# A change to a kernel

A Trainium2 kernel in Tile for eight cores. Each change is traced through the code before it is run; then its result is given, and at the end why.

## The inputs

From the reference program:

~~~python
D_MODEL = 2048
BATCH = 1
SEQ = 256
DEPTH = 2
N_A_LAYERS = DEPTH // 2
N_B_LAYERS = DEPTH - N_A_LAYERS
CONV_WIDTH = 31
HEAD_DIM = 128
N_HEADS = D_MODEL // HEAD_DIM
N_KV_HEADS = 4
GROUP = N_HEADS // N_KV_HEADS
WINDOWS = (128, 512, 2048)
DILATIONS = (1, 4, 16)
BLOCK = 128
PAD_UNIT = math.lcm(*DILATIONS) * BLOCK
ROPE_THETA = 500000.0
ROT_DIM = HEAD_DIM // 4
D_FF = 4 * D_MODEL
NORM_EPS = 1e-6
LN_EPS = 1e-5
kernel_name = "yoco_conformer_dilated_hybrid"
_drawn_inputs = setup_float32
def setup_float32(seed: int = 0) -> dict:
    key = jax.random.key(0)
    ks = jax.random.split(key, 20)
    D = D_MODEL
    f32 = jnp.float32
    def nrm(k, shape, scale):
        return jax.random.normal(k, shape, f32) * scale
    return {
        "x": nrm(ks[0], (BATCH, SEQ, D), 1.0),
        "norm_mix": 1.0 + nrm(ks[1], (DEPTH, D), 0.01),
        "norm_mlp": 1.0 + nrm(ks[2], (DEPTH, D), 0.01),
        "conv_w_in": nrm(ks[3], (N_A_LAYERS, D, 2 * D), D ** -0.5),
        "conv_b_in": nrm(ks[4], (N_A_LAYERS, 2 * D), 0.02),
        "conv_w_dw": nrm(ks[5], (N_A_LAYERS, CONV_WIDTH, D), CONV_WIDTH ** -0.5),
        "conv_b_dw": nrm(ks[6], (N_A_LAYERS, D), 0.02),
        "conv_ln_g": 1.0 + nrm(ks[7], (N_A_LAYERS, D), 0.01),
        "conv_ln_b": nrm(ks[8], (N_A_LAYERS, D), 0.02),
        "conv_w_out": nrm(ks[9], (N_A_LAYERS, D, D), D ** -0.5),
        "conv_b_out": nrm(ks[10], (N_A_LAYERS, D), 0.02),
        "kv_norm": 1.0 + nrm(ks[11], (D,), 0.01),
        "w_kv": nrm(ks[12], (D, 2 * N_KV_HEADS * HEAD_DIM), D ** -0.5),
        "attn_w_q": nrm(ks[13], (N_B_LAYERS, D, N_HEADS * HEAD_DIM), D ** -0.5),
        "attn_w_o": nrm(ks[14], (N_B_LAYERS, N_HEADS * HEAD_DIM, D), (N_HEADS * HEAD_DIM) ** -0.5),
        "mlp_w_in": nrm(ks[15], (DEPTH, D, D_FF), D ** -0.5),
        "mlp_w_out": nrm(ks[16], (DEPTH, D_FF, D), D_FF ** -0.5),
        "final_norm": 1.0 + nrm(ks[17], (D,), 0.01),
    }
def setup_float32(seed=0):
    import zlib
    import numpy as np
    out = dict(_drawn_inputs(seed))
    spreads = {}
    factors = {'norm_mix': 8.0,
     'norm_mlp': 5.094,
     'conv_b_in': 4.06,
     'conv_ln_g': 7.894,
     'conv_ln_b': 4.591,
     'conv_b_out': 2.69,
     'kv_norm': 34.566,
     'final_norm': 32.13,
     'conv_b_dw': 4.216}
    for name, (base, spread) in spreads.items():
        noise = np.random.default_rng([zlib.crc32(name.encode()), seed]).standard_normal(out[name].shape)
        drawn = base * np.exp(spread * noise) if base else spread * noise
        out[name] = __import__('jax').numpy.asarray(drawn.astype(out[name].dtype))
    for name, factor in factors.items():
        out[name] = (out[name] * factor).astype(out[name].dtype)
    return out
def setup_inputs():
    return {k: jnp.asarray(v).astype(jnp.bfloat16) for k, v in setup_float32(0).items()}
~~~

## The kernel

This version passes the check below.

~~~python
import math
import numpy as np
import concourse.bass as bass
from concourse import mybir
BF = mybir.dt.bfloat16
F16 = mybir.dt.float16
F32 = mybir.dt.float32
I32 = mybir.dt.int32
ACT = mybir.ActivationFunctionType
OP = mybir.AluOpType
AX = mybir.AxisListType
ALL = ("core_a", "core_b", "hbm")
EPS = 1e-6
LN_EPS = 1e-5
SYNC = mybir.DependencyInfo(mybir.DependencyClass.Sync, mybir.DependencyReason.DATA)
def input_shard_spec():
    return {
        "conv_w_dw": (None, None, ALL),
        "conv_b_dw": (None, ALL),
        "conv_ln_g": (None, ALL),
        "conv_ln_b": (None, ALL),
        "conv_w_out": (None, None, ALL),
        "conv_b_out": (None, ALL),
        "norm_mlp": (None, ALL),
        "final_norm": (ALL,),
        "attn_w_q": (None, None, ALL),
        "attn_w_o": (None, None, ALL),
        "mlp_w_in": (None, None, ALL),
        "mlp_w_out": (None, ALL, None),
    }
def _bf16(a):
    import ml_dtypes
    return a.astype(ml_dtypes.bfloat16)
def _mask_table():
    q = np.arange(256)
    d = q[:, None] - q[None, :]
    cnt = ((d >= 0) & (d <= 128)).astype(np.float64)
    cnt += ((d >= 0) & (d % 4 == 0)) + 0.0
    cnt += ((d >= 0) & (d % 16 == 0)) + 0.0
    add = np.where(cnt > 0, np.log(np.maximum(cnt, 1)) * math.sqrt(128.0), -1e30).astype(np.float32)
    t = np.zeros((128, 384), np.float32)
    t[:, 0:128] = add[0:128, 0:128]
    t[:, 128:384] = add[128:256, :]
    hi = _bf16(t)
    lo = _bf16(np.where(t < -1e29, 0.0, t - hi.astype(np.float32)))
    return np.concatenate([hi, lo], axis=1)
def _rope_table():
    t = np.zeros((128, 128), np.float32)
    inv = 500000.0 ** (-np.arange(0, 32, 2, dtype=np.float32) / 32)
    ang = np.arange(256, dtype=np.float32)[:, None] * inv[None, :].astype(np.float32)
    c, s = np.cos(ang), np.sin(ang)
    for h in range(2):
        ch, sh = c[128 * h: 128 * h + 128], s[128 * h: 128 * h + 128]
        t[:, 64 * h: 64 * h + 64] = np.concatenate([ch, ch, -sh, sh], axis=1)
    return t
def kernel(tc, ins, outs):
    nc = tc.nc
    G = [list(range(8))]
    out = outs[0]
    PE = mybir.EngineType.PE
    pid = nc.partition_id()
    from contextlib import ExitStack
    with ExitStack() as st:
        cp = st.enter_context(tc.sbuf_pool(name="const", bufs=1))
        wp = st.enter_context(tc.sbuf_pool(name="wts", bufs=1))
        mp = st.enter_context(tc.sbuf_pool(name="mlpw", bufs=3))
        rp = st.enter_context(tc.sbuf_pool(name="recv", bufs=1))
        kp = st.enter_context(tc.sbuf_pool(name="work", bufs=2))
        pm = st.enter_context(tc.psum_pool(name="pm", bufs=5))
        pt = st.enter_context(tc.psum_pool(name="pt", bufs=3))
        st.enter_context(tc.manual_schedule())
        window = []
        def load(dst, src_):
            i = nc.sync.dma_start(out=dst, in_=src_)
            window.append(i)
            depth = 4 if len(window) <= 12 else 6
            if len(window) > depth:
                tc.add_manual_dep(i.ins, window[-1 - depth].ins.name, SYNC, reason="pace the weight loads")
        def rows(v, n):
            return v.rearrange("(t p) -> t p", p=128)
        early = mp.tile([128, 16384], BF, name="mw", tag="mw")
        xs = [early[:, 2048 * h: 2048 * h + 2048] for h in range(2)]
        xT = early[:, 4096:8192].bitcast(F16).rearrange("p (k t) -> p k t", k=16)
        def load_x(h):
            for c in range(2):
                if (h, c) == (0, 1):
                    nc.gpsimd.dma_start(out=xs[0][:, 1024:2048], in_=ins["x"][0, 0:128, 1024:2048])
                    continue
                load(xs[h][:, 1024 * c: 1024 * c + 1024], ins["x"][0, 128 * h: 128 * h + 128, 1024 * c: 1024 * c + 1024])
        load_x(0)
        wci = wp.tile([128, 16, 2, 256], BF, name="wci", tag="wci")
        src = ins["conv_w_in"][0, :, :].rearrange("(k p) (two r c) -> p k two r c", p=128, two=2, r=8)
        for q in range(4):
            for two in (1, 0):
                load(wci[:, 4 * q: 4 * q + 4, two, :], src[:, 4 * q: 4 * q + 4, two, bass.ds(pid, 1), :])
        load_x(1)
        xown = cp.tile([128, 2, 256], BF, name="xown")
        load(xown[:], ins["x"][0, :, :].rearrange("(h p) c -> p h c", p=128)[:, :, bass.ds(pid * 256, 256)])
        def load_cols(w, ap):
            for k in range(0, 16, 2):
                load(w[:, k: k + 2, :], ap[128 * k: 128 * k + 256, :].rearrange("(k p) c -> p k c", p=128))
        def load_in(l):
            w = mp.tile([128, 16, 1024], BF, name="mw", tag="mw")
            for c in range(4):
                for k in range(0, 16, 2):
                    load(w[:, k: k + 2, 256 * c: 256 * c + 256],
                         ins["mlp_w_in"][l, 128 * k: 128 * k + 256, 256 * c: 256 * c + 256].rearrange("(k p) c -> p k c", p=128))
            return w
        def load_out(l):
            w = mp.tile([128, 8, 2048], BF, name="mw", tag="mw")
            for k in range(8):
                for c in range(4):
                    load(w[:, k, 512 * c: 512 * c + 512], ins["mlp_w_out"][l, 128 * k: 128 * k + 128, 512 * c: 512 * c + 512])
            return w
        wco = wp.tile([128, 16, 256], BF, name="wco", tag="wco")
        load_cols(wco, ins["conv_w_out"][0, :, :])
        win0 = load_in(0)
        wout0 = load_out(0)
        cmask = nc.inline_tensor(_mask_table(), name="cmask")
        msk = cp.tile([128, 768], BF, name="msk")
        load(msk[:], cmask[:, :])
        crope = nc.inline_tensor(_rope_table(), name="crope")
        rope = cp.tile([128, 128], F32, name="rope")
        load(rope[:], crope[:, :])
        blank = early[:, 12288:12800]
        nc.vector.memset(blank, 0.0)
        warm_bank = pt.tile([128, 512], F32, name="warm", tag="ptr")
        def warm(n, cols=512):
            for _ in range(n):
                nc.tensor.matmul(warm_bank[:, 0:cols], lhsT=blank[:, 0:128], rhs=blank[:, 0:cols], start=True, stop=True)
        warm(8)
        cid = nc.inline_tensor(_bf16(np.eye(128, dtype=np.float32)), name="cid")
        idb = cp.tile([128, 128], BF, name="idb")
        nc.scalar.dma_start(out=idb[:], in_=cid[:, :])
        nc.scalar.preload_act_table(ACT.Sigmoid)
        colsA = cp.tile([16, 128], BF, name="colsA")
        nc.scalar.dma_start(out=colsA[:], in_=rows(ins["norm_mix"][0, :], 16))
        dwr = cp.tile([32, 256], BF, name="dwr")
        nc.vector.memset(dwr[:], 0.0)
        nc.scalar.dma_start(out=dwr[0:31, :], in_=ins["conv_w_dw"][0, :, :])
        colsB = cp.tile([16, 128], BF, name="colsB")
        nc.vector.memset(colsB[:], 0.0)
        nc.gpsimd.dma_start(out=colsB[4:6, :], in_=rows(ins["conv_ln_g"][0, :], 2))
        nc.gpsimd.dma_start(out=colsB[6:8, :], in_=rows(ins["conv_ln_b"][0, :], 2))
        nc.gpsimd.dma_start(out=colsB[8:10, :], in_=rows(ins["norm_mlp"][0, :], 2))
        nc.gpsimd.dma_start(out=colsB[10:12, :], in_=rows(ins["norm_mlp"][1, :], 2))
        nc.gpsimd.dma_start(
            out=colsB[0:4, :],
            in_=ins["conv_b_in"][0, :].rearrange("(two r t p) -> r two t p", two=2, r=8, p=128)[bass.ds(pid, 1), :, :, :])
        brow = cp.tile([1, 2, 256], BF, name="brow")
        nc.gpsimd.dma_start(out=brow[0:1, 0, :], in_=ins["conv_b_dw"][0:1, :])
        nc.gpsimd.dma_start(out=brow[0:1, 1, :], in_=ins["conv_b_out"][0:1, :])
        idh = cp.tile([128, 128], F16, name="idh")
        nc.vector.tensor_copy(out=idh[:], in_=idb[:])
        idf = cp.tile([128, 128], F32, name="idf")
        nc.vector.tensor_copy(out=idf[:], in_=idb[:])
        eps = cp.tile([128, 1], F32, name="eps")
        nc.vector.memset(eps[:], EPS)
        ones = cp.tile([1, 128], BF, name="ones")
        nc.vector.memset(ones[:], 1.0)
        u = cp.tile([128, 2, 288], F16, name="u")
        nc.vector.memset(u[:, :, 0:32], 0.0)
        recv_tiles = []
        def recv(shape, name, dt=F16):
            t = rp.tile(shape, dt, name=name)
            recv_tiles.append(t)
            return t
        yr = [[[recv([128, 8, 128], f"yr{b}{h}{t}") for t in range(2)] for h in range(2)] for b in range(2)]
        art = [[recv([128, 2, 8, 64], f"ar{h}{t}") for t in range(2)] for h in range(2)]
        ar = [[art[h][c // 2][:, c % 2, :, :] for c in range(4)] for h in range(2)]
        orr = [[art[h][t][:].rearrange("p c r f -> p (c r f)").rearrange("p (r a) -> p r a", r=8) for t in range(2)] for h in range(2)]
        sr = [[recv([128, 8, 4 if i == 0 else 3 if (h, i) == (1, 4) else 2], f"sr{h}_{i}", F32) for i in range(5)] for h in range(2)]
        res = [cp.tile([128, 256], F32, name=f"res{h}") for h in range(2)]
        NS = 60
        cc = st.enter_context(tc.collective(replica_groups=G, shared_outs=[t[:] for t in recv_tiles], sems=NS))
        nsem = [0]
        def allgather(dst, src_):
            s = cc.sems[nsem[0]]
            nsem[0] += 1
            inc = cc.remote_dma_broadcast_einops(dst, src_, remote_sem=s, repeat="R p a -> S p R a")
            cc.wait_inc(s, inc, acquire=[dst])
        def allgather2(dst, src_, dst2, src2):
            s = cc.sems[nsem[0]]
            nsem[0] += 1
            inc = cc.remote_dma_broadcast_einops(dst, src_, remote_sem=s, repeat="R p a -> S p R a")
            inc += cc.remote_dma_broadcast_einops(dst2, src2, remote_sem=s, repeat="R p a -> S p R a")
            cc.wait_inc(s, inc, acquire=[dst, dst2])
        def alltoall(dst, src_):
            s = cc.sems[nsem[0]]
            nsem[0] += 1
            inc = cc.remote_dma_broadcast_einops(dst, src_, remote_sem=s, rearrange="R p S f -> S p R f")
            cc.wait_inc(s, inc, acquire=[dst])
        def mm(o, l, r, a, b):
            nc.tensor.matmul(o, lhsT=l, rhs=r, start=a, stop=b)
        def inv_sqrt(w, between=None):
            y = kp.tile([128, 1], F32, name="nwt")
            t = kp.tile([128, 1], F32, name="nwt2")
            nc.vector.tensor_scalar(out=y[:].bitcast(I32), in0=w[:].bitcast(I32), scalar1=-0.5,
                                    scalar2=float(0x5F3759DF - 2 ** 30), op0=OP.mult, op1=OP.add)
            between and between()
            for c in (3.0, 12.0):
                nc.vector.scalar_tensor_tensor(out=t[:], in0=w[:], scalar=y[:], in1=y[:], op0=OP.mult, op1=OP.mult)
                between and between()
                nc.vector.scalar_tensor_tensor(out=y[:], in0=t[:], scalar=c, in1=y[:], op0=OP.add, op1=OP.mult)
                between and between()
            return y
        def rms16(sum_ap, between=None):
            w = kp.tile([128, 1], F32, name="rstd")
            nc.vector.tensor_scalar(out=w[:], in0=sum_ap, scalar1=-1.0 / 2048, scalar2=EPS, op0=OP.mult, op1=OP.subtract)
            between and between()
            return inv_sqrt(w, between)
        scale = [None, None]
        def set_scale(h, n16):
            s = cp.tile([128, 2], F32, name=f"scale{h}", tag=f"scale{h}", bufs=3)
            nc.vector.tensor_scalar(out=s[:, 0:1], in0=n16[:], scalar1=0.0625, scalar2=1.0, op0=OP.mult, op1=OP.min)
            nc.vector.reciprocal(out=s[:, 1:2], in_=s[:, 0:1])
            scale[h] = s
        def row_of(col):
            p = pt.tile([128, 128], F32, name="prow", tag="ptr")
            mm(p[:], col.broadcast_to([128, 128]), idf[:], True, True)
            r = kp.tile([128, 128], F32, name="rowb", bufs=3)
            nc.scalar.activation(out=r[:], in_=p[:], func=ACT.Copy)
            return r
        def cols_of(raw, n, name):
            p = pt.tile([128, n], BF, name="pcol", tag="ptr")
            nc.tensor.transpose(p[:], raw[:], idb[0:n, 0:n])
            c = cp.tile([128, n], F32, name=name)
            nc.vector.tensor_copy(out=c[:], in_=p[:])
            return c
        gx = cols_of(colsA, 16, "gx")
        dwc = cp.tile([128, 2, 32], F32, name="dwc")
        diag = wp.tile([128, 2, 31, 128], BF, name="diag", tag="diag")
        def diags(t, taps, eng="v"):
            for tap in taps:
                o, col = diag[:, t, tap, :], dwc[:, t, tap: tap + 1]
                if eng == "a":
                    nc.scalar.activation(out=o, in_=idb[:], func=ACT.Copy, scale=col)
                else:
                    e = nc.vector if eng == "v" else nc.gpsimd
                    e.tensor_scalar(out=o, in0=idb[:], scalar1=col, scalar2=None, op0=OP.mult)
        def transpose_x(h, k):
            p = pt.tile([128, 4, 128], BF, name="ptx", tag="ptr")
            for j in range(4):
                nc.tensor.transpose(p[:, j, :], xs[h][:, 128 * (k + j): 128 * (k + j) + 128], idb[:])
            for j in range(4):
                dst, col = xT[:, k + j, 128 * h: 128 * h + 128], gx[:, k + j: k + j + 1]
                if k % 8:
                    nc.scalar.activation(out=dst, in_=p[:, j, :], func=ACT.Copy, scale=col)
                else:
                    nc.vector.tensor_scalar(out=dst, in0=p[:, j, :], scalar1=col, scalar2=None, op0=OP.mult)
        def x_square(h):
            ssx = kp.tile([128, 2], F32, name="ssx")
            for c in range(2):
                sqx = early[:, 8192 + 2048 * h + 1024 * c: 9216 + 2048 * h + 1024 * c]
                nc.scalar.activation(out=sqx, in_=xs[h][:, 1024 * c: 1024 * c + 1024], func=ACT.Square,
                                     scale=1.0 / math.sqrt(2048.0), accum_out=ssx[:, c: c + 1])
            return ssx
        rx_steps, rxs = {}, {}
        def x_rstd_steps(h, ssx):
            w = kp.tile([128, 1], F32, name="rstd")
            nc.vector.scalar_tensor_tensor(out=w[:], in0=ssx[:, 0:1], scalar=-1.0, in1=ssx[:, 1:2], op0=OP.mult, op1=OP.subtract)
            yield
            nc.vector.tensor_scalar(out=w[:], in0=w[:], scalar1=EPS, scalar2=None, op0=OP.subtract)
            yield
            y = kp.tile([128, 1], F32, name="nwt")
            t = kp.tile([128, 1], F32, name="nwt2")
            nc.vector.tensor_scalar(out=y[:].bitcast(I32), in0=w[:].bitcast(I32), scalar1=-0.5,
                                    scalar2=float(0x5F3759DF - 2 ** 30), op0=OP.mult, op1=OP.add)
            yield
            for c in (3.0, 12.0):
                nc.vector.scalar_tensor_tensor(out=t[:], in0=w[:], scalar=y[:], in1=y[:], op0=OP.mult, op1=OP.mult)
                yield
                nc.vector.scalar_tensor_tensor(out=y[:], in0=t[:], scalar=c, in1=y[:], op0=OP.add, op1=OP.mult)
                yield
            rxs[h] = kp.tile([128, 1], F32, name="ratio")
            nc.vector.tensor_scalar(out=rxs[h][:], in0=y[:], scalar1=0.0625, scalar2=None, op0=OP.mult)
            yield
            set_scale(h, y)
            yield
        KORD = list(range(0, 16, 2)) + list(range(1, 16, 2))
        SC = 1.0 / math.sqrt(128.0)
        kT = cp.tile([128, 256], F16, name="kT")
        vv = cp.tile([128, 2, 128], F16, name="vv")
        def ktile(buf, k):
            return buf[k % 2][:, k // 2, :]
        def glu(h, t, pa, pg, row):
            g = kp.tile([128, 128], F32, name="gl", tag="gl", bufs=6)
            nc.vector.tensor_tensor(out=g[:], in0=pg, in1=row[:], op=OP.mult)
            nc.scalar.activation(out=g[:], in_=g[:], func=ACT.Sigmoid, bias=cb[:, 2 + t: 3 + t])
            a = kp.tile([128, 128], F32, name="al", tag="gl", bufs=6)
            nc.vector.tensor_tensor(out=a[:], in0=pa, in1=row[:], op=OP.mult)
            return lambda: nc.vector.scalar_tensor_tensor(out=u[:, t, 32 + 128 * h: 160 + 128 * h], in0=a[:], scalar=cb[:, t: t + 1],
                                                          in1=g[:], op0=OP.add, op1=OP.mult)
        def norm_scale(h, t):
            y = kp.tile([128, 128], F16, name="y16", bufs=3)
            nc.vector.tensor_scalar(out=y[:], in0=res[h][:, 128 * t: 128 * t + 128], scalar1=scale[h][:, 0:1], scalar2=None, op0=OP.mult)
            return y
        def norm_pay(y, t, gain):
            q = pt.tile([128, 128], F16, name="ptr", tag="ptr")
            nc.tensor.transpose(q[:], y[:], idh[:])
            pay = kp.tile([128, 128], F16, name="pay", tag="pay", bufs=4)
            if gain is None:
                nc.vector.tensor_copy(out=pay[:], in_=q[:])
            else:
                nc.vector.tensor_scalar(out=pay[:], in0=q[:], scalar1=gain[:, t: t + 1], scalar2=None, op0=OP.mult)
            return pay
        def square_sum(h, t, ss):
            sq = kp.tile([128, 128], F32, name="sq", tag="gl", bufs=6)
            nc.scalar.activation(out=sq[:], in_=res[h][:, 128 * t: 128 * t + 128], func=ACT.Square, accum_out=ss[:, t: t + 1])
        def norm_ratio(h, i):
            tot = kp.tile([128, 1], F32, name="tot")
            nc.vector.tensor_reduce(out=tot[:], in_=sr[h][i][:, :, 0:2], axis=AX.XY, op=OP.add)
            n16 = rms16(tot[:])
            rc = kp.tile([128, 1], F32, name="ratio")
            nc.vector.tensor_scalar(out=rc[:], in0=n16[:], scalar1=scale[h][:, 1:2], scalar2=0.0625, op0=OP.mult, op1=OP.mult)
            set_scale(h, n16)
            return rc
        def bank():
            return pm.tile([128, 512], F32, name="pmm", tag="pmm")
        def conv(h, between=None):
            if h == 0:
                ssx = x_square(0)
                for k in range(0, 16, 4):
                    transpose_x(0, k)
                yield
                for _ in x_rstd_steps(0, ssx):
                    between()
                rx = rxs[0]
                yield
                pu = [bank() for _ in range(4)]
                for q in range(3):
                    for m in (2, 3, 0, 1):
                        for k in range(4 * q, 4 * q + 4):
                            mm(pu[m][:, 0:128], wci[:, k, m // 2, 128 * (m % 2): 128 * (m % 2) + 128], xT[:, k, 0:128], k == 0, False)
                yield
                for t in range(2):
                    for m in (2 + t, t):
                        for k in range(12, 16):
                            mm(pu[m][:, 0:128], wci[:, k, m // 2, 128 * t: 128 * t + 128], xT[:, k, 0:128], False, k == 15)
                    if t == 0:
                        row = row_of(rx[:])
                    glu(0, t, pu[t][:, 0:128], pu[2 + t][:, 0:128], row)()
            else:
                ssx = x_square(1)
                yield
                rx_steps[1] = x_rstd_steps(1, ssx)
                transpose_x(1, 0)
                transpose_x(1, 4)
                transpose_x(1, 8)
                transpose_x(1, 12)
                yield
                ps = []
                for t in range(2):
                    p = bank()
                    for two in (1, 0):
                        for k in range(16):
                            mm(p[:, 128 * two: 128 * two + 128], wci[:, k, two, 128 * t: 128 * t + 128], xT[:, k, 128:256], k == 0, k == 15)
                        if two == 0 or t:
                            yield
                    ps.append(p)
                for _ in rx_steps[1]:
                    pass
                row = row_of(rxs[1][:])
                fins = [glu(1, t, ps[t][:, 0:128], ps[t][:, 128:256], row) for t in range(2)]
                for fin in fins:
                    fin()
            yield
            ps = [bank() for _ in range(2)]
            ss = kp.tile([128, 4], F32, name="ss4")
            for t in range(2):
                o = ps[t][:, 0:128]
                mm(o, ones[:], brow[0:1, 0, 128 * t: 128 * t + 128], True, False)
                for tap in range(31):
                    if tap == 16:
                        yield
                    s0 = 128 * h + tap + 2
                    mm(o, u[:, t, s0: s0 + 128], diag[:, t, tap, :], False, tap == 30)
                yield
                nc.vector.tensor_reduce(out=ss[:, t: t + 1], in_=o, axis=AX.X, op=OP.add)
                sq = kp.tile([128, 128], F32, name="sq", tag="gl", bufs=6)
                nc.scalar.activation(out=sq[:], in_=o, func=ACT.Square, scale=math.sqrt(2048.0), accum_out=ss[:, 2 + t: 3 + t])
                if t:
                    allgather(sr[h][0][:], ss[:])
                    yield
            def other():
                if h == 0:
                    next(rx_steps[1], None)
            tot = kp.tile([128, 2], F32, name="tot2")
            nc.vector.tensor_reduce(out=tot[:], in_=sr[h][0][:].rearrange("p r (j t) -> p j r t", j=2), axis=AX.XY, op=OP.add)
            other()
            w = kp.tile([128, 1], F32, name="rstd")
            nc.vector.scalar_tensor_tensor(out=w[:], in0=tot[:, 0:1], scalar=tot[:, 0:1], in1=tot[:, 1:2], op0=OP.mult, op1=OP.subtract)
            other()
            nc.vector.tensor_scalar(out=w[:], in0=w[:], scalar1=0.0, scalar2=LN_EPS * 2048.0 * 2048.0, op0=OP.min, op1=OP.subtract)
            mu = kp.tile([128, 1], F32, name="mu")
            nc.vector.tensor_scalar(out=mu[:], in0=tot[:, 0:1], scalar1=1.0 / 2048, scalar2=None, op0=OP.mult)
            r = inv_sqrt(w, other)
            nmr = kp.tile([128, 1], F32, name="nmr")
            nc.vector.scalar_tensor_tensor(out=nmr[:], in0=mu[:], scalar=-1.0, in1=r[:], op0=OP.mult, op1=OP.mult)
            zs = [kp.tile([128, 128], F16, name="z", bufs=4) for _ in range(2)]
            nc.vector.tensor_scalar(out=zs[0][:], in0=ps[0][:, 0:128], scalar1=mu[:], scalar2=r[:], op0=OP.subtract, op1=OP.mult)
            nc.scalar.activation(out=zs[1][:], in_=ps[1][:, 0:128], func=ACT.Identity, scale=r[:], bias=nmr[:])
            yield
            vs = []
            for t in range(2):
                q = pt.tile([128, 128], F16, name="ptr", tag="ptr")
                nc.tensor.transpose(q[:], zs[t][:], idh[:])
                v = kp.tile([128, 128], F32, name="al", tag="gl", bufs=6)
                if t:
                    nc.scalar.activation(out=v[:], in_=q[:], func=ACT.Identity, scale=lng[:, 1:2], bias=cb[:, 7:8])
                else:
                    nc.vector.tensor_scalar(out=v[:], in0=q[:], scalar1=lng[:, 0:1], scalar2=cb[:, 6:7], op0=OP.mult, op1=OP.add)
                sv = kp.tile([128, 128], F32, name="gl", tag="gl", bufs=6)
                vs.append((v, sv))
            for v, sv in vs:
                nc.scalar.activation(out=sv[:], in_=v[:], func=ACT.Sigmoid)
            for t in range(2):
                pay = kp.tile([128, 128], F16, name="pay", tag="pay", bufs=4)
                nc.vector.tensor_tensor(out=pay[:], in0=vs[t][0][:], in1=vs[t][1][:], op=OP.mult)
                allgather(yr[0][h][t][:], pay[:])
            yield
            yield from proj_norm(h, 1, yr[0][h], wco, brow[0:1, 1, :], xown[:, h, :], cb[:, 8:10], yr[1][h])
        def proj_norm(h, i, buf, w, bias_row, old, gain, dst):
            p = bank()
            if bias_row is not None:
                mm(p[:, 0:256], ones[:], bias_row, True, False)
            for n, k in enumerate(KORD):
                mm(p[:, 0:256], ktile(buf, k), w[:, k, :], n == 0 and bias_row is None, n == 15)
            ss = kp.tile([128, 2], F32, name="ss2")
            for t in range(2):
                cs = slice(128 * t, 128 * t + 128)
                nc.vector.tensor_tensor(out=res[h][:, cs], in0=p[:, cs], in1=old[:, cs], op=OP.add)
            ys = [norm_scale(h, t) for t in range(2)]
            for t in range(2):
                square_sum(h, t, ss)
            yield
            pays = [norm_pay(ys[t], t, gain) for t in range(2)]
            allgather(dst[0][:], pays[0][:])
            allgather2(dst[1][:], pays[1][:], sr[h][i][:], ss[:])
            yield
        def mlp(h, i, win, wout, buf, last):
            hid = kp.tile([128, 8, 128], F16, name="hid")
            def relu_square(g, p):
                rl = kp.tile([128, 4, 128], F32, name="rl", tag="f2k", bufs=2)
                nc.vector.scalar_tensor_tensor(out=rl[:], in0=p, scalar=0.0, in1=row[:].unsqueeze(1).broadcast_to([128, 4, 128]),
                                               op0=OP.max, op1=OP.mult)
                nc.scalar.activation(out=hid[:, 4 * g: 4 * g + 4, :], in_=rl[:], func=ACT.Square, scale=0.25)
            pbs = []
            for f in range(8):
                if f % 4 == 0:
                    pbs.append(bank()[:].rearrange("p (m t) -> p m t", m=4))
                for n, k in enumerate(KORD):
                    mm(pbs[-1][:, f % 4, :], win[:, k, 128 * f: 128 * f + 128], ktile(buf, k), n == 0, n == 15)
                if f == 3:
                    rc = norm_ratio(h, i)
                if f == 5:
                    row = row_of(rc[:])
                    relu_square(0, pbs[0])
                if f == 7:
                    relu_square(1, pbs[1])
                yield
            part = kp.tile([128, 4, 8, 64], F16, name="part", tag="part")
            ss = kp.tile([128, 3], F32, name="ss3") if last and h else kp.tile([128, 2], F32, name="ss2")
            def wk(k, c, s0, s1):
                return wout[:, k, :].rearrange("p (s c) -> p s c", s=8)[:, s0: s1, 64 * c: 64 * c + 64]
            def reduce(c):
                red = kp.tile([128, 64], F32, name="red")
                nc.vector.tensor_reduce(out=red[:], in_=ar[h][c].rearrange("p r c -> p c r"), axis=AX.X, op=OP.add)
                rs = res[h][:, 64 * c: 64 * c + 64]
                nc.vector.tensor_tensor(out=rs, in0=rs, in1=red[:], op=OP.add)
            def send(t):
                if last:
                    cs = slice(128 * t, 128 * t + 128)
                    f = kp.tile([128, 128], BF, name="fin", bufs=4)
                    nc.vector.tensor_tensor(out=f[:], in0=res[h][:, cs], in1=gfin[:, cs], op=OP.mult)
                    square_sum(h, t, ss)
                    if t:
                        allgather(sr[h][4][:], ss[:])
                    allgather(yr[0][h][t][:].bitcast(BF), f[:])
                else:
                    pay = norm_pay(norm_scale(h, t), t, None)
                    square_sum(h, t, ss)
                    if t:
                        allgather2(yr[0][h][1][:], pay[:], sr[h][2][:], ss[:])
                    else:
                        allgather(yr[0][h][0][:], pay[:])
            early_k = 2 if h == 0 and not last else 0
            outb = [None] * 5
            def out_mm(c, ks):
                for k in ks:
                    if k == 0:
                        outb[c] = bank()[:, 0: 512 if c < 3 else 256].rearrange("p (s c) -> p s c", c=64)
                    w = wk(k, c, 0, 8) if c < 3 else wk(k, 3, 4 * (c - 3), 4 * (c - 3) + 4)
                    mm(outb[c], hid[:, k, :], w, k == 0, k == 7)
            for c in range(early_k):
                out_mm(c, range(4))
                yield
            for c in range(3):
                if c >= early_k:
                    out_mm(c, range(4))
                    yield
                out_mm(c, range(4, 8))
                p = outb[c]
                nc.scalar.activation(out=part[:, c, :, :], in_=p, func=ACT.Copy, scale=16.0)
                alltoall(ar[h][c], part[:, c, :, :])
                if c:
                    reduce(c - 1)
                yield
            for half in range(2):
                out_mm(3 + half, range(8))
                p = outb[3 + half]
                dst = part[:, 3, 4 * half: 4 * half + 4, :]
                if half:
                    nc.scalar.activation(out=dst, in_=p, func=ACT.Copy, scale=16.0)
                    alltoall(ar[h][3], part[:, 3, :, :])
                    send(0)
                    reduce(2)
                    yield
                else:
                    nc.vector.tensor_scalar(out=dst, in0=p, scalar1=16.0, scalar2=None, op0=OP.mult)
                    yield
            if last and h:
                cs = slice(128, 192)
                f = kp.tile([128, 128], BF, name="fin", bufs=4)
                nc.vector.tensor_tensor(out=f[:, 0:64], in0=res[h][:, cs], in1=gfin[:, cs], op=OP.mult)
                sq = kp.tile([128, 128], F32, name="sq", tag="gl", bufs=6)
                nc.scalar.activation(out=sq[:, 0:64], in_=res[h][:, cs], func=ACT.Square, accum_out=ss[:, 1:2])
                allgather(yr[0][h][1][:, :, 0:64].bitcast(BF), f[:, 0:64])
                cs = slice(192, 256)
                banks = [bank() for _ in range(2)]
                for b in banks:
                    mm(b[:, 0:64], idf[:], res[h][:, cs], True, False)
                for b in banks:
                    for r in range(8):
                        mm(b[:, 0:64], idh[:], ar[h][3][:, r, :], False, r == 7)
                nc.scalar.activation(out=sq[:, 64:128], in_=banks[0][:, 0:64], func=ACT.Square, accum_out=ss[:, 2:3])
                nc.vector.tensor_tensor(out=f[:, 64:128], in0=banks[1][:, 0:64], in1=gfin[:, cs], op=OP.mult)
                allgather(sr[h][4][:], ss[:])
                allgather(yr[0][h][1][:, :, 64:128].bitcast(BF), f[:, 64:128])
            else:
                reduce(3)
                send(1)
            yield
        def attn(h):
            rc = norm_ratio(h, 2)
            cs = kp.tile([128, 64], F32, name="cs")
            nc.vector.tensor_scalar(out=cs[:], in0=rope[:, 64 * h: 64 * h + 64], scalar1=rc[:], scalar2=None, op0=OP.mult)
            p = bank()
            for n, k in enumerate(KORD):
                mm(p[:], ktile(yr[0][h], k), wqkv[:, k, :], n == 0, n == 15)
                if n == 7:
                    yield
            nk = 128 * (h + 1)
            m0 = 0 if h == 0 else 128
            psb = bank()
            ps = psb[:].rearrange("p (j k) -> p j k", j=2)
            for part_ in range(2):
                mm(ps[:, :, 0:nk], idb[:], msk[:, 384 * part_ + m0: 384 * part_ + m0 + nk].unsqueeze(1).broadcast_to([128, 2, nk]),
                   part_ == 0, False)
            qf = kp.tile([128, 512], F32, name="qf", tag="f2k", bufs=2)
            nc.scalar.activation(out=qf[:], in_=p[:], func=ACT.Copy)
            pv = qf[:, 0:384].rearrange("p (n d) -> p n d", n=3)
            qk = kp.tile([128, 3, 128], F16, name="qk")
            def table(a, b):
                return cs[:, a: b].unsqueeze(1).broadcast_to([128, 3, b - a])
            ta = kp.tile([128, 3, 32], F32, name="ta")
            tb = kp.tile([128, 3, 32], F32, name="tb")
            nc.scalar.activation(out=qk[:, :, 32:128], in_=pv[:, :, 32:128], func=ACT.Copy, scale=rc[:])
            nc.vector.tensor_tensor(out=ta[:], in0=pv[:, :, 0:32], in1=table(0, 32), op=OP.mult)
            nc.vector.tensor_tensor(out=tb[:, :, 0:16], in0=pv[:, :, 16:32], in1=table(32, 48), op=OP.mult)
            nc.vector.tensor_tensor(out=tb[:, :, 16:32], in0=pv[:, :, 0:16], in1=table(48, 64), op=OP.mult)
            nc.vector.tensor_tensor(out=qk[:, :, 0:32], in0=ta[:], in1=tb[:], op=OP.add)
            nc.scalar.activation(out=vv[:, h, :], in_=qf[:, 384:512], func=ACT.Copy, scale=rc[:])
            yield
            pk = pt.tile([128, 128], F16, name="pk", tag="ptr")
            nc.tensor.transpose(pk[:], qk[:, 2, :], idh[:])
            pq = pt.tile([128, 2, 128], F16, name="pq", tag="ptr")
            for j in range(2):
                nc.tensor.transpose(pq[:, j, :], qk[:, j, :], idh[:])
            qT = kp.tile([128, 2, 128], F16, name="qT")
            nc.scalar.activation(out=kT[:, 128 * h: 128 * h + 128], in_=pk[:], func=ACT.Copy)
            nc.vector.tensor_copy(out=qT[:], in_=pq[:])
            yield
            for j in range(2):
                mm(ps[:, j, 0:nk], qT[:, j, :], kT[:, 0:nk], False, j == 1)
            nm = kp.tile([128, 2], F32, name="nm")
            nc.vector.tensor_reduce(out=nm[:], in_=ps[:, :, 0:nk], axis=AX.X, op=OP.max)
            nc.vector.tensor_scalar(out=nm[:], in0=nm[:], scalar1=-SC, scalar2=None, op0=OP.mult)
            pe = kp.tile([128, 2, 256], F16, name="pe")
            ls = [kp.tile([128, 1], F32, name=f"ls{j}") for j in range(2)]
            pn = kp.tile([128, 2, 256], F16, name="pn", bufs=1)
            for j in range(2):
                nc.scalar.activation(out=pe[:, j, 0:nk], in_=ps[:, j, 0:nk], func=ACT.Exp, scale=SC, bias=nm[:, j: j + 1],
                                     accum_out=ls[j][:])
                nc.vector.reciprocal(out=ls[j][:], in_=ls[j][:])
                nc.vector.tensor_scalar(out=pn[:, j, 0:nk], in0=pe[:, j, 0:nk], scalar1=ls[j][:], scalar2=None, op0=OP.mult)
            yield
            pT = [kp.tile([128, 2, 128], F16, name=f"pT{j}") for j in range(2)]
            for j in range(2):
                pp = pt.tile([128, 2, 128], F16, name="pp", tag="ptr")
                for b in range(h + 1):
                    nc.tensor.transpose(pp[:, b, :], pn[:, j, 128 * b: 128 * b + 128], idh[:])
                if j:
                    nc.scalar.activation(out=pT[j][:, 0: h + 1, :], in_=pp[:, 0: h + 1, :], func=ACT.Copy)
                else:
                    nc.vector.tensor_copy(out=pT[j][:, 0: h + 1, :], in_=pp[:, 0: h + 1, :])
            yield
            for j in range(2):
                o = pt.tile([128, 128], F32, name="po", tag="ptr")
                for b in range(h + 1):
                    mm(o[:], vv[:, b, :], pT[j][:, b, :], b == 0, b == h)
                pay = kp.tile([128, 128], F16, name="pay", tag="pay", bufs=4)
                if j:
                    nc.scalar.activation(out=pay[:], in_=o[:], func=ACT.Copy)
                else:
                    nc.vector.tensor_copy(out=pay[:], in_=o[:])
                allgather(orr[h][j], pay[:])
            yield
            yield from proj_norm(h, 3, orr[h], wo, None, res[h], cb[:, 10:12], yr[1][h])
        def finish(h):
            tot = kp.tile([128, 1], F32, name="tot")
            nc.vector.tensor_reduce(out=tot[:], in_=sr[h][4][:], axis=AX.XY, op=OP.add)
            rc = kp.tile([128, 1], F32, name="ratio")
            nc.scalar.activation(out=rc[:], in_=tot[:], func=ACT.Sqrt, scale=1.0 / 2048, bias=eps[:])
            nc.vector.reciprocal(out=rc[:], in_=rc[:])
            ob = kp.tile([128, 8, 2, 128], BF, name="ob", tag="part")
            for i, (t, r0, r1) in enumerate(((0, 5, 8), (0, 0, 2), (1, 0, 2), (0, 2, 5), (1, 2, 5), (1, 5, 8))):
                rs = slice(r0, r1)
                dst, src_ = ob[:, rs, t, :], yr[0][h][t][:, rs, :].bitcast(BF)
                if i == 0:
                    nc.scalar.activation(out=dst, in_=src_, func=ACT.Copy, scale=rc[:])
                else:
                    nc.vector.tensor_scalar(out=dst, in0=src_, scalar1=rc[:], scalar2=None, op0=OP.mult)
            for r0, r1, eng in ((0, 2, nc.sync), (2, 5, nc.sync), (5, 8, nc.scalar)):
                eng.dma_start(out=out[0, 128 * h: 128 * h + 128, 256 * r0: 256 * r1],
                              in_=ob[:, r0: r1, :, :].rearrange("p r t c -> p (r t c)"))
        def run(gens, order):
            for ch in order:
                next(gens[int(ch)], None)
        taps0 = iter(range(31))
        conv_gen = [conv(0, lambda: diags(0, [next(taps0)])), conv(1)]
        run(conv_gen, "0")
        pdw = pt.tile([128, 2, 32], BF, name="pdw", tag="ptr")
        for t in range(2):
            nc.tensor.transpose(pdw[:, t, :], dwr[:, 128 * t: 128 * t + 128], idb[0:32, 0:32])
        nc.vector.tensor_copy(out=dwc[:], in_=pdw[:])
        diags(0, [next(taps0) for _ in range(12)])
        diags(1, range(13, 31), "p")
        run(conv_gen, "0")
        diags(0, [next(taps0) for _ in range(5)])
        diags(0, taps0, "a")
        run(conv_gen, "0")
        cb = cols_of(colsB, 16, "cb")
        lng = cp.tile([128, 2], F32, name="lng")
        nc.vector.tensor_scalar(out=lng[:], in0=cb[:, 4:6], scalar1=128.0, scalar2=None, op0=OP.mult)
        run(conv_gen, "0")
        diags(1, range(0, 3), "a")
        diags(1, range(3, 13))
        run(conv_gen, "100000")
        run(conv_gen, "11001")
        colsC = cp.tile([32, 128], BF, name="colsC")
        nc.gpsimd.dma_start(out=colsC[0:16, :], in_=rows(ins["norm_mix"][1, :], 16))
        nc.gpsimd.dma_start(out=colsC[16:32, :], in_=rows(ins["kv_norm"][:], 16))
        run(conv_gen, "1101011")
        wraw = wp.tile([128, 16, 512], BF, name="wraw", tag="diag")
        run(conv_gen, "111")
        for k in range(0, 16, 4):
            for two in range(2):
                for j in (k, k + 2):
                    load(wraw[:, j: j + 2, 256 + 128 * two: 384 + 128 * two],
                         ins["w_kv"][128 * j: 128 * j + 256, 512 * two: 512 * two + 512].rearrange("(k p) c -> p k c", p=128)[
                             :, :, bass.ds((pid // 2) * 128, 128)])
            for j in (k, k + 2):
                load(wraw[:, j: j + 2, 0:256], ins["attn_w_q"][0, 128 * j: 128 * j + 256, :].rearrange("(k p) c -> p k c", p=128))
        mlp_gen = [mlp(h, 1, win0, wout0, yr[1][h], False) for h in range(2)]
        run(mlp_gen, "00000")
        run(conv_gen, "1")
        run(mlp_gen, "00000")
        run(conv_gen, "1")
        run(mlp_gen, "0")
        run(conv_gen, "1")
        nc.scalar.preload_act_table(ACT.Exp)
        wo = wp.tile([128, 16, 256], BF, name="wo", tag="wco")
        load_cols(wo, ins["attn_w_o"][0, :, :])
        win1 = load_in(1)
        wout1 = load_out(1)
        gfin = cp.tile([128, 256], BF, name="gfin")
        load(gfin[:], ins["final_norm"][:].rearrange("(o c) -> o c", o=1).broadcast_to([128, 256]))
        cq = cols_of(colsC, 32, "cq")
        wqkv = wp.tile([128, 16, 512], F16, name="wqkv", tag="wci")
        def scale_qkv(ks):
            for k in ks:
                nc.vector.tensor_scalar(out=wqkv[:, k, 0:256], in0=wraw[:, k, 0:256], scalar1=cq[:, k: k + 1], scalar2=None, op0=OP.mult)
                kv = (wqkv[:, k, 256:512], wraw[:, k, 256:512], cq[:, 16 + k: 17 + k])
                if k % 4 == 3:
                    nc.vector.tensor_scalar(out=kv[0], in0=kv[1], scalar1=kv[2], scalar2=None, op0=OP.mult)
                else:
                    nc.scalar.activation(out=kv[0], in_=kv[1], func=ACT.Copy, scale=kv[2])
        run(mlp_gen, "00000")
        run(mlp_gen, "11")
        run(mlp_gen, "0")
        scale_qkv(range(0, 8))
        run(mlp_gen, "11")
        scale_qkv(range(8, 12))
        run(mlp_gen, "11")
        scale_qkv(range(12, 16))
        attn_gen = [attn(0), attn(1)]
        def through_attention(a, mlp_, h):
            for n_attn, n_mlp in ((2, 1), (1, 1), (1, 2), (1, 1), (1, 2), (1, 1), (1, 2)):
                for _ in range(n_attn):
                    next(a[h], None)
                for _ in range(n_mlp):
                    next(mlp_[1 - h], None)
        through_attention(attn_gen, mlp_gen, 0)
        first = mlp_gen
        mlp_gen = [mlp(h, 3, win1, wout1, yr[1][h], True) for h in range(2)]
        run(mlp_gen, "000")
        run(first, "1")
        run(mlp_gen, "000")
        through_attention(attn_gen, mlp_gen, 1)
        run(mlp_gen, "111")
        nc.scalar.preload_act_table(ACT.Sqrt)
        run(mlp_gen, "0")
        run(mlp_gen, "11")
        finish(0)
        run(mlp_gen, "111")
        run(mlp_gen, "11111111")
        run(mlp_gen, "11")
        finish(1)
~~~

## The check

Each version is built for the chip and then run in the instruction-level simulator with its race detector on. The run must end, and the outputs must be finite and agree with the reference within bounds. A version can fail by a data race, a semaphore race, a deadlock, NaN or inf, wrong values, a read of memory that it has not written, or a refusal by the build. The simulator fills memory that was never written with NaN and refuses most reads of bytes that still belong to an earlier tile. Tile gives a tile its slot at its first write; tiles of one tag take their slots in the order in which the code first writes them, while other ready work may be reordered; a deadlock over slots is found when the kernel is built.

## Change 1, to the kernel above

~~~diff
--- before.py
+++ after.py
@@ -513,6 +513,8 @@
                 if half:
                     nc.scalar.activation(out=dst, in_=p, func=ACT.Copy, scale=16.0)
                     alltoall(ar[h][3], part[:, 3, :, :])
+                    if not last:
+                        yield
                     send(0)
                     reduce(2)
                     yield
@@ -644,10 +646,9 @@
         for t in range(2):
             nc.tensor.transpose(pdw[:, t, :], dwr[:, 128 * t: 128 * t + 128], idb[0:32, 0:32])
         nc.vector.tensor_copy(out=dwc[:], in_=pdw[:])
-        diags(0, [next(taps0) for _ in range(12)])
         diags(1, range(13, 31), "p")
         run(conv_gen, "0")
-        diags(0, [next(taps0) for _ in range(5)])
+        diags(0, [next(taps0) for _ in range(9)])
         diags(0, taps0, "a")
         run(conv_gen, "0")
         cb = cols_of(colsB, 16, "cb")
@@ -697,10 +698,10 @@
                 else:
                     nc.scalar.activation(out=kv[0], in_=kv[1], func=ACT.Copy, scale=kv[2])
         run(mlp_gen, "00000")
-        run(mlp_gen, "11")
-        run(mlp_gen, "0")
+        run(mlp_gen, "10")
+        run(mlp_gen, "110")
         scale_qkv(range(0, 8))
-        run(mlp_gen, "11")
+        run(mlp_gen, "1")
         scale_qkv(range(8, 12))
         run(mlp_gen, "11")
         scale_qkv(range(12, 16))
~~~

### Trace

1. The diff, hunk by hunk.
 - `mlp`: under `if not last:` a new `yield` between `alltoall(ar[h][3], ...)` and `send(0)`. It touches the order of work and the number of `next` calls that each layer-0 MLP generator needs.
 - Conv start: `diags(0, [next(taps0) for _ in range(12)])` is removed and the 5 becomes 9. This touches `taps0`, `diag[:, 0, ...]`, and the Vector/Scalar split.
 - Driver strings after `scale_qkv` is defined: "11","0","11","11" become "10","110","1","11". This touches the step counts of `mlp_gen[0]` and `mlp_gen[1]`.

2. Taps. Does every tap of `diag[:, 0]` still get written? `x_rstd_steps` yields 1 (w), 1 (subtract), 1 (seed), 4 (two Newton rounds), 1 (ratio), 1 (scale), which is 9. `between()` therefore takes 9 taps, 0 to 8, in the second `run(conv_gen, "0")`. The list then takes 9, taps 9 to 17, and `diags(0, taps0, "a")` takes the other 13, 18 to 30. The total is 31. Before, it was 12 + 9 + 5 + 5 = 31. No `next` meets the end of the iterator.

3. Is `dwc` written before the first `between()`? `nc.vector.tensor_copy(out=dwc[:], in_=pdw[:])` precedes the second `run(conv_gen, "0")`, so yes. The extra Scalar taps use `nc.scalar.activation(out=o, in_=idb[:], func=ACT.Copy, scale=col)`, an SBUF bf16 output with a [128,1] fp32 scale; the Trainium skill's page on ScalarE lists the scale as an immediate or a per-partition pointer. All 31 taps are issued before the fifth conv step reads `diag`. This hunk closes.

4. Yields of `mlp(0, 1, ..., False)`. The f loop gives 8. With `early_k` = 2 the early loop gives 2; c = 0 and c = 1 give 1 each; c = 2 gives 2, reaching 14. Half 0 gives the 15th. Half 1 now gives the 16th after the `alltoall` and the 17th after `send(0)`, `reduce(2)`. The tail `reduce(3)`, `send(1)` ends in the 18th. Before, there were 17.

5. Steps given to generator 0: 5 + 5 + 1 + 5 = 16, then "10" makes 17 and "110" makes 18. The tail runs in the 18th, before `attn_gen` is driven. Generator 0 is compensated by one added "0".

6. Yields of `mlp(1, 1, ..., False)`. `early_k` is 0, so the f loop gives 8, and c = 0, 1, 2 give 2 each, reaching 14. Half 0 is the 15th, the new yield the 16th, `send(0)`/`reduce(2)` the 17th, and the tail the 18th. The new `yield` tests only `last`, so it affects h = 1 too.

7. Does generator 1 get 18 steps? "10" gives 1, "110" gives 2, "1" gives 1, "11" gives 2: 6, the same as the old 2 + 2 + 2. `through_attention(attn_gen, mlp_gen, 0)` drives `mlp_[1 - h]`, which is generator 1, by 1 + 1 + 2 + 1 + 2 + 1 + 2 = 10, reaching 16. `run(first, "1")` makes 17. After `first = mlp_gen`, `mlp_gen` is rebound, and every later run drives the new pair. The total is 17, exactly the old need and one short of 18.

8. What is lost? The 17th step stops after `reduce(2)`. The tail of h = 1 never runs: `reduce(3)`, and in `send(1)` the line `allgather2(yr[0][h][1][:], pay[:], sr[h][2][:], ss[:])`. That is the only line that writes `sr[1][2]`: `proj_norm` uses i = 1 and 3, conv uses 0, and the last layer uses 4.

9. Who reads it? `attn(1)` starts with `rc = norm_ratio(h, 2)`, whose `tensor_reduce` has `in_=sr[h][i][:, :, 0:2]` with h = 1, i = 2. The tile belongs to pool `rp` with its own name and is listed in `shared_outs`; no printed line fills it. Its bytes are unwritten on all eight cores, so the read meets the simulator's NaN fill. If that read were let through, `rc` would carry NaN into the queries and keys.

10. Other effects of the missing tail. `yr[0][1][1]` was gathered by `conv(1)`, so `attn(1)` would read the old conv payload there, finite but stale. `res[1][:, 192:256]` lacks its MLP sum. No wait is left dangling, because the wait belongs to the same unexecuted `allgather2` call, so a hang does not follow. The `ar[1][3]` exchange is still sent and waited for in the 16th step.

11. Weighing. The tap hunk is sound and generator 0 is balanced. The deciding fault is certain on every schedule: generator 1 needs 18 steps and receives 17, so `norm_ratio(1, 2)` reads `sr[1][2]`, which nothing has written. NaN downstream and stale `yr[0][1][1]` come behind that read. The forecast is a failure by reading unwritten memory, with NaN as the nearest alternative label.

Verdict before the run: it reads memory that it has not written, or goes out of bounds (chance of passing: 2 in 100).

### Result

The version read memory that it had not written, or went out of bounds.

~~~text
concourse.bass_interp.WorkerFailure: Worker process crashed during simulation: 1 (exit code 1), 2 (exit code 1), 3 (exit code 1), 4 (exit code 1), 5 (exit code 1), 6 (exit code 1), 7 (exit code 1), 8 (exit code 1)
Worker 1 raised RuntimeError: Attempt to read data for sbuf tensor sr1_2_276 (id: 43) accessed memory that's uninitialized
(The other workers' errors are in this exception's `raised`, and on stderr.)
~~~

## Trying a fix

Steps 6 to 9 of the trace found this fault: `sr1_2` in the message is `sr[1][2]`, read uninitialized because generator 1 receives 17 of its 18 steps. A repair can supply the 18th before `attn(1)`; widening `run(first, "1")` does so and keeps the new gap after `alltoall`.

~~~diff
--- before.py
+++ after.py
@@ -717,5 +717,5 @@
         mlp_gen = [mlp(h, 3, win1, wout1, yr[1][h], True) for h in range(2)]
         run(mlp_gen, "000")
-        run(first, "1")
+        run(first, "11")
         run(mlp_gen, "000")
         through_attention(attn_gen, mlp_gen, 1)
~~~

The two steps now issue `send(0)` with `reduce(2)`, then `reduce(3)` with `send(1)`, so `sr[1][2]` and `yr[0][1][1]` are gathered before `attn(1)` starts. Earlier steps keep their places. The count of collectives stays the same, and `ss2` still has its first write after the last step of `attn(0)`. The remaining risk is an ordering or slot fault hidden behind the early crash, perhaps in the moved taps or in the later sends; it looks small. Chance of passing: 88 in 100.

The patched version passed the check.

The pass confirms that the eighteenth step was all the check still missed; the patched version was not run on a chip. The count of collectives is the same only against the kernel before change 1; the failing version issued one fewer, and the patch brings back the `allgather2` of the tail for h = 1. The patch cures the fault and keeps all three hunks, though no run tested the tap hunk alone. It gives up the three layer-1 steps that stood between `reduce(2)` and the tail. Restoring `run(mlp_gen, "11")` before `scale_qkv(range(8, 12))` would also supply the step, but leave nothing between `alltoall` and `send(0)` for h = 1.

## Why change 1 failed

The deciding rule is generator counting, from the code: a hand-stepped generator executes the code after its last reached `yield` only if one more `next` arrives, and `next(gen, None)` reports no shortage. Before the change, each layer-0 generator needed 17 steps and received exactly 17, so both tails ran.

A chip would be harmed too (not run): the read would return leftover bytes.

The trace in hindsight. The forecast was right. Steps 6 to 9 decided it, and their step counts and the unwritten `sr[1][2]` hold.

One clause of step 10 is false: the 16th step sends `ar[1][3]`, but its `cc.wait_inc` only declares the count and holds no engine; later accesses of that buffer and the end of the kernel do the waiting. The conclusion that no hang follows is not affected.

The failing run settles the unwritten `sr[1][2]`. The stale `yr[0][1][1]` and the partial `res[1]` in step 10 are not settled by it; the patched version has neither, since the tail runs there. Its pass also agrees with the closing of the tap hunk in steps 2 and 3.

To carry over. When a `yield` is added to a generator that several driver strings step by hand, count the steps for every instance through its last call, including those given inside helpers and after a rename such as `first = mlp_gen`.
